# A change to a kernel

A Trainium2 kernel in Tile. Each change is traced through the code before it is run; then its result is given, and at the end why.

## The inputs

From the reference program:

~~~python
D_MODEL = 1024
BATCH = 1
SEQ = 256
DEPTH = 2
GRID_W = 64
CTX_LEN = 256
CONV_DIM = 512
CONV_WIDTH = 31
NA_HEADS = 8
NA_HEAD_DIM = 64
NA_DIM = NA_HEADS * NA_HEAD_DIM
NA_KH_MAX = 8
NA_KW = 16
C_HEADS = 16
C_KV_HEADS = 4
C_GROUP = C_HEADS // C_KV_HEADS
C_HEAD_DIM = 64
C_WINDOW = 128
C_BLOCK = 128
ROPE_BASE = 10000.0
N_GROUPS = 4
EXPERTS_PER_GROUP = 4
N_EXPERTS = N_GROUPS * EXPERTS_PER_GROUP
TOP_K = 2
D_EXPERT = 256
LN_EPS = 1e-5
NEG_INF = -1e30
kernel_name = 'hybrid_conv_natten_swa_hmoe_dit'
_drawn_inputs = setup_inputs
def setup_inputs(seed: int = 0) -> dict:
    key = jax.random.key(seed)
    ks = iter(jax.random.split(key, 32))
    f32 = jnp.float32
    n_even = (DEPTH + 1) // 2
    n_odd = DEPTH // 2
    beta = (8.0 * DEPTH) ** -0.25
    ab_cols = 2 * CONV_DIM + 3 * NA_DIM
    gqa_cols = (C_HEADS + 2 * C_KV_HEADS) * C_HEAD_DIM
    def nrm(shape, scale):
        return jax.random.normal(next(ks), shape, f32) * scale
    return {
        'x': nrm((BATCH, SEQ, D_MODEL), 1.0),
        'c': nrm((BATCH, D_MODEL), 1.0),
        'ctx': nrm((BATCH, CTX_LEN, D_MODEL), 1.0),
        'c_ctx': nrm((D_MODEL,), 1.0),
        'ada_w': nrm((DEPTH, D_MODEL, 6 * D_MODEL), 0.5 * D_MODEL ** -0.5),
        'ada_b': nrm((DEPTH, 6 * D_MODEL), 0.02),
        'ln_g': 1.0 + nrm((DEPTH, 2, D_MODEL), 0.02),
        'ln_b': nrm((DEPTH, 2, D_MODEL), 0.02),
        'ab_w_in': nrm((n_even, D_MODEL, ab_cols), D_MODEL ** -0.5),
        'ab_b_in': nrm((n_even, ab_cols), 0.02),
        'conv_w': nrm((n_even, CONV_WIDTH, CONV_DIM), CONV_WIDTH ** -0.5),
        'conv_b': nrm((n_even, CONV_DIM), 0.02),
        'conv_ln_g': 1.0 + nrm((n_even, CONV_DIM), 0.02),
        'conv_ln_b': nrm((n_even, CONV_DIM), 0.02),
        'na_rpb': nrm((n_even, NA_HEADS, 2 * NA_KH_MAX - 1, 2 * NA_KW - 1), 0.1),
        'ab_w_out': nrm((n_even, CONV_DIM + NA_DIM, D_MODEL), beta * (CONV_DIM + NA_DIM) ** -0.5),
        'ab_b_out': nrm((n_even, D_MODEL), 0.02),
        'gqa_w_in': nrm((n_odd, D_MODEL, gqa_cols), D_MODEL ** -0.5),
        'gqa_sink': nrm((n_odd, C_HEADS), 0.5),
        'gqa_w_out': nrm((n_odd, C_HEADS * C_HEAD_DIM, D_MODEL), beta * (C_HEADS * C_HEAD_DIM) ** -0.5),
        'router_group': nrm((DEPTH, D_MODEL, N_GROUPS), D_MODEL ** -0.5),
        'router_expert': nrm((DEPTH, D_MODEL, N_EXPERTS), D_MODEL ** -0.5),
        'exp_w_gate': nrm((DEPTH, N_EXPERTS, D_MODEL, D_EXPERT), D_MODEL ** -0.5),
        'exp_w_up': nrm((DEPTH, N_EXPERTS, D_MODEL, D_EXPERT), D_MODEL ** -0.5),
        'exp_w_down': nrm((DEPTH, N_EXPERTS, D_EXPERT, D_MODEL), beta * D_EXPERT ** -0.5),
    }
def setup_inputs(seed=0):
    import zlib
    import numpy as np
    out = dict(_drawn_inputs(seed))
    spreads = {}
    factors = {'ctx': 5.114,
     'ada_b': 6.403,
     'ab_b_in': 8.0,
     'conv_b': 8.0,
     'conv_ln_g': 52.905,
     'conv_ln_b': 51.701,
     'na_rpb': 64.0,
     'ab_b_out': 8.0,
     'gqa_sink': 64.0}
    for name, (base, spread) in spreads.items():
        noise = np.random.default_rng([zlib.crc32(name.encode()), seed]).standard_normal(out[name].shape)
        drawn = base * np.exp(spread * noise) if base else spread * noise
        out[name] = jnp.asarray(drawn.astype(out[name].dtype))
    for name, factor in factors.items():
        out[name] = (out[name] * factor).astype(out[name].dtype)
    return out
~~~

## The kernel

This version passes the check below. Parts that the changes do not touch are left out, as marked.

~~~python
from contextlib import ExitStack, contextmanager
from itertools import chain
import numpy as np
import concourse.bass as bass
import concourse.bacc as bacc
import concourse.tile as tile
from concourse import mybir
from concourse.bass_utils import run_bass_kernel_spmd
F32 = mybir.dt.float32
F32R = mybir.dt.float32r
BF = mybir.dt.bfloat16
I32 = mybir.dt.int32
AF = mybir.ActivationFunctionType
OP = mybir.AluOpType
# ... lines 15 to 40 left out
TAIL0 = 2
# ... lines 42 to 59 left out
    after = {}
# ... lines 61 to 102 left out
def plan1():
# ... lines 104 to 110 left out
    at = {}
    for x, c in ORDER1:
        at[x, c] = n
# ... lines 114 to 124 left out
    for u, e in enumerate(map(experts, UNITS)):
# ... lines 126 to 130 left out
        for f in range(2):
            lo = ("DVE", .6) if u == N - 1 else ("POOL", 1.25)
# ... lines 133 to 169 left out
    at = {}
    for x, c in ORDER0:
        at[x, c] = n
# ... lines 173 to 217 left out
class Kern:
    def __init__(self, ctx, tc, d, out):
        self.tc, self.nc, self.d, self.out = tc, tc.nc, d, out
        self.C = ctx.enter_context(tc.tile_pool(name="consts", bufs=1))
# ... lines 222 to 230 left out
        self.tiles = {}
        self.issued = 0
        self.after = {}
# ... lines 234 to 237 left out
        self.wq = []
        self.limit = 1 << 30
        self.W = None
# ... lines 241 to 250 left out
        self.W = old
# ... lines 252 to 292 left out
    def take(self, i=None):
        t, self.held = self.tiles.pop(min(self.tiles) if i is None else i)
        return t
    def release(self, held=None):
        held = held or self.held
        if self.lent or held[0] is self.raw:
            self.free.append(held)
        self.pump()
    def part(self, name):
        self.turn[name] ^= 1
        return self.wsp.tile([128, 2048], F32R, name=f"{name}{self.turn[name]}")
    def split(self, pool=False, n=1, bufs=None, low=False):
        w = self.take()
        h, l = bufs or (self.part("wh"), self.part("wl"))
        for i in range(n):
            s = slice(i * 2048 // n, (i + 1) * 2048 // n)
            if pool:
                self.nc.gpsimd.tensor_scalar(h[:, s], w[:, s], 1.0, 0.0, op0=OP.mult, op1=OP.add)
            else:
                self.nc.scalar.copy(h[:, s], w[:, s])
            (self.nc.gpsimd if pool or low else self.nc.vector).tensor_tensor(l[:, s], w[:, s], h[:, s].bitcast(F32), op=OP.subtract)
        self.release()
        return h, l
    def split_steps(self, n):
        w, held = self.take(), self.held
# ... lines 318 to 336 left out
    def pv(self):
        return self.ps.tile([128, 512], F32, name="pv", bufs=1)
    def aux(self):
        return self.ps.tile([128, 512], F32, name="aux", bufs=1)
# ... lines 341 to 344 left out
    def rowload(self, pool, name, src, n, bufs=1):
# ... lines 346 to 348 left out
    def load_consts(self):
# ... lines 350 to 358 left out
        self.ident = self.cb[:, C_ID:C_ID + 128]
# ... lines 360 to 366 left out
        self.rout = P.tile([128, 2, 8, 32], F32, name="rout")
# ... lines 368 to 431 left out
    def row_mod(self, p, g, j0, c, h):
        r = 32 * (j0 + h) + c
        self.nc.tensor.matmul(p, self.ident[:, r:r + 1].to_broadcast([128, 128]), self.adar[g], start=True, stop=True)
# ... lines 435 to 452 left out
    def table(self, f):
        self.nc.scalar.activation(self.C.tile([128, 1], F32, name="tab"), self.ident[:, 0:1], f)
    def transposes(self, src, k0, p=None):
        p = self.tp() if p is None else p
        for k in range(4):
            self.nc.tensor.transpose(p[:, k * 128:(k + 1) * 128], src[:, (k0 + k) * 128:(k0 + k + 1) * 128], self.ident)
        return p
    def hl_from(self, h, l, src, bias=None):
        if bias is None:
            self.nc.scalar.copy(h, src)
            self.nc.vector.tensor_tensor(l, src, h.bitcast(F32), op=OP.subtract)
        else:
            self.nc.scalar.activation(h, src, AF.Identity, bias=bias)
            self.nc.vector.scalar_tensor_tensor(l, src, bias, h.bitcast(F32), op0=OP.add, op1=OP.subtract)
    def inproj0(self, M, bo):
        nc, d, W = self.nc, self.d, self.W
# ... lines 469 to 485 left out
        w, held = self.take(), self.held
        nxt = self.part("wh"), self.part("wl")
        def cut(i):
            s = slice(i * 512, i * 512 + 512)
            nc.scalar.copy(nxt[0][:, s], w[:, s])
            nc.gpsimd.tensor_tensor(nxt[1][:, s], w[:, s], nxt[0][:, s].bitcast(F32), op=OP.subtract)
        lo = None
        for kt in range(8):
# ... lines 494 to 499 left out
            nc.scalar.copy(uh[:, kt], u)
            if lo:
                lo()
            lo = lambda kt=kt, u=u: nc.vector.tensor_tensor(ul[:, kt], u, uh[:, kt].bitcast(F32), op=OP.subtract)
        lo()
        self.release(held)
# ... lines 506 to 509 left out
        def conv(i):
# ... lines 511 to 516 left out
            for t in range(31):
                self.bgq.append(lambda t=t: tap(t))
# ... lines 519 to 533 left out
        parts = [nxt, self.split()]
        for c in range(8):
# ... lines 536 to 541 left out
            if c == 0:
# ... lines 543 to 546 left out
                nc.scalar.dma_start(self.rout, d["rout"])
# ... lines 548 to 552 left out
            parts.append(self.split())
            self.bg(TAPS_IN[c])
        pv = [self.mm() for _ in range(4)]
        for half in range(2):
            w = parts[8 + half]
            for t in range(4):
                for k in range(4):
                    kt = half * 4 + k
                    sl, ts = slice(k * 512, k * 512 + 512), slice(t * 128, t * 128 + 128)
                    self.mm3(pv[t], (uh[:, kt, ts], ul[:, kt, ts]), (w[0][:, sl], w[1][:, sl]), kt == 0, kt == 7)
            self.ada(ADA_IN[8 + half])
            self.bg(TAPS_IN[8 + half])
        for t in range(4):
            nc.scalar.copy(v[:, t, :], pv[t])
        return qT, kT, v, acc
    def attend(self, jobs, scores, vap, out, pa=None, sinks=None, hook=None):
        nc, W = self.nc, self.W
        S, P, T, R = {}, {}, {}, {}
# ... lines 571 to 573 left out
        def exps(i):
# ... lines 575 to 580 left out
            P[i] = pa[i % 4] if pa else W.tile([128, 512], F32, name="pexp", bufs=5)
# ... lines 582 to 591 left out
        def flip(i):
# ... lines 593 to 595 left out
            for k in range(nk // 128):
                nc.tensor.transpose(t[:, k * 128:(k + 1) * 128], p[:, k * 128:(k + 1) * 128], self.ident)
            T[i] = W.tile([128, 512], F32, name="pT", bufs=4)
            nc.scalar.copy(T[i][:, :nk], t[:, :nk])
        def pv(j):
            nk = jobs[j][2]
            po = self.pv()
            for k in range(nk // 128):
                for s in range(2):
                    nc.tensor.matmul(po[64 * s:64 * s + 64, :128], vap(jobs[j + s], k),
                                     T[j + s][:, k * 128:(k + 1) * 128], start=(k == 0),
                                     stop=(k == nk // 128 - 1), skip_group_check=True)
            del T[j], T[j + 1]
            return lambda: out(jobs[j], po)
        for i in range(n + 5):
# ... lines 611 to 621 left out
            if i % 2 and 0 <= i - 5 < n:
                done = pv(i - 5)
# ... lines 624 to 627 left out
    def attn0(self, M, bo, qT, kT, v, acc):
        nc, d, W = self.nc, self.d, self.W
# ... lines 630 to 634 left out
        def load_rp():
            hp = len(rp)
            rp.append(ra[:, hp % 2])
# ... lines 638 to 665 left out
        def hook(i):
            if i in WO_AT0:
                wo.append(self.split_steps(8))
# ... lines 669 to 675 left out
            if i > 32:
                banks.append(self.mm())
                nc.scalar.copy(banks[-1], bo[:, 0:512])
# ... lines 679 to 683 left out
        def cstats(t):
            p = self.tp()
            for i in range(4):
                nc.tensor.transpose(p[:, i * 128:(i + 1) * 128], acc[:, i, t // 2, t % 2 * 128:t % 2 * 128 + 128],
                                    self.ident)
# ... lines 689 to 691 left out
            nc.scalar.copy(cn[t], p)
            nc.vector.bn_stats(cst[:, t], p)
            nc.vector.bn_aggr(cmv[:, t], cst[:, t])
        def conv_ln():
# ... lines 696 to 704 left out
            for i in range(4):
                p = self.tp()
                for t in range(4):
                    nc.tensor.transpose(p[:, t * 128:(t + 1) * 128], cn[t][:, i * 128:(i + 1) * 128], self.ident)
# ... lines 709 to 712 left out
        for t in range(4):
            self.bgq.append(lambda t=t: cstats(t))
# ... lines 715 to 718 left out
    def outproj(self, l, cath, catl, tiles, order, base, hook=None, bias=None, banks=None):
        nc, T = self.nc, len(tiles)
        st, ends = {}, {}
        def bank(h):
            p = self.mm()
            if bias is not None:
                nc.scalar.copy(p, bias[:, h * 512:h * 512 + 512])
# ... lines 726 to 759 left out
        for n, g in enumerate(order[:2]):
            w = self.wq.pop(0)
# ... lines 762 to 768 left out
            if n == 0:
                self.wq.append(self.split())
                self.wq.append(self.split(bufs=[self.area(i, [2048], F32R) for i in ((0, 1) if l else (0, 2))], low=l == 0))
        name = {x: f"{x}{i}" for x, i in self.turn.items()}
        if l == 0:
            *steps, td, lg = self.tokens(tiles)
        else:
            self.lend_parts(len(self.stream), *(f"{x}{i ^ 1}" for x, i in self.turn.items()))
# ... lines 777 to 779 left out
        w = self.wq
        self.wq = []
# ... lines 782 to 814 left out
        if l:
            assert self.issued == self.at1[LENT1]
            self.free.append((self.hl, "H1", self.issued + 1))
# ... lines 818 to 823 left out
        parts = [*name.values(), *(f"{x}{i}" for x, i in self.turn.items())]
# ... lines 825 to 844 left out
    def logits(self, p, w, x):
        for kt in range(8):
            j = 32 * (kt % 4)
            self.nc.tensor.matmul(p[j:j + 32, :x(kt).shape[1]], w[:, kt], x(kt), start=(kt < 4), stop=(kt > 3),
                                  skip_group_check=True)
    def four(self, p):
        return p[:, 128:256].rearrange("p (j n) -> p n j", j=4)[:, 0:20]
    def tokens1(self):
        nc, W, P = self.nc, self.W, self.nc.gpsimd
        gb = self.affine(1)
        lg = self.C.tile([128, 2, 20], F32, name="lg")
        R = W.tile([128, 512], F32, name="pexp", bufs=5)
        R, self.lgt = R[:, :256].rearrange("p (k n) -> p k n", k=8), R[:, 256:].rearrange("p (t n) -> p t n", t=2)
        nc.vector.tensor_tensor(R, self.rout[:, 1], gb[:, 0, :, 1:2].to_broadcast([128, 8, 32]), op=OP.mult)
        td = [[], []]
        q = self.pv()
        self.logits(q, self.rout[:, 1], lambda kt: gb[:, 1, kt, 1:2])
# ... lines 862 to 868 left out
        def token(E, t, h):
            n = self.nt(2 + t)
            s = slice(h * 512, h * 512 + 512)
            x[t, h] = self.C.tile([128, 512], F32, name=("rope", "ada4")[h]) if t else W.tile([128, 512], F32, name="pexp", bufs=5)
# ... lines 873 to 879 left out
        def whole(t):
            nc.vector.tensor_scalar(lT[t], q[t][:, :128], cv, None, op0=OP.add)
            nc.tensor.transpose(q[t][:, 128:256], lT[t], self.ident)
# ... lines 883 to 885 left out
        def high(t, h):
            s = slice(h * 512, h * 512 + 512)
            nc.scalar.copy(td[0][t][:, s], x[t, h])
        def low(t, h):
            s = slice(h * 512, h * 512 + 512)
            nc.vector.tensor_tensor(td[1][t][:, s], x[t, h], td[0][t][:, s].bitcast(F32), op=OP.subtract)
        def first():
            p = turn(0)
            for h in range(2):
                nc.scalar.copy(x[0][h], p[h])
            for h in range(2):
                list(token(P, 0, h))
            q.append(self.pv())
            logits(0)
            self.m5p = [self.row_mod(self.mm(), 4, 2, 1, h) for h in range(2)]
        def second():
# ... lines 902 to 909 left out
            for h in range(2):
                nc.scalar.copy(x[1][h], p[h])
# ... lines 912 to 916 left out
            q.append(self.aux())
# ... lines 918 to 927 left out
        return first, second, td, lg
    def rows_1(self):
        nc, P = self.nc, self.nc.gpsimd
        self.gb1 = self.area(4, [2, 1024])
        for i, name in enumerate(("ln_g", "ln_b")):
# ... lines 933 to 935 left out
        for h in range(2):
            s = slice(h * 512, h * 512 + 512)
            x = self.W.tile([128, 512], F32, name="pexp", bufs=5)
# ... lines 939 to 942 left out
    def tokens(self, tiles):
        nc, C = self.nc, self.C
# ... lines 945 to 947 left out
        tT = self.part("wh").bitcast(F32).rearrange("p (a k n) -> p a k n", a=2, k=8)
        td = self.dram.tile([T * 128, 1024], F32, name="td")
        tr = self.part("wl").bitcast(F32).rearrange("p (a n) -> p a n", a=2)
# ... lines 951 to 964 left out
        def back(t):
            x = tT[:, t % 2]
            p = self.pv()
            self.logits(p, self.rout[:, l], lambda kt: x[:, kt])
            yield
            lT = self.W.tile([128, 512], F32, name="pT", bufs=4)[:, :128]
            nc.scalar.copy(lT, p[:, :128])
            q = [self.mm(), self.mm()]
            for h in range(2):
                for k in range(4):
                    nc.tensor.transpose(q[h][:, k * 128:(k + 1) * 128], x[:, 4 * h + k], self.ident)
                if h == 0:
                    nc.tensor.transpose(p[:, 128:256], lT, self.ident)
            tt = tr[:, t % 2]
            def copies():
                nc.scalar.copy(tt[:, 0:512], q[0])
                (nc.scalar.copy if t > 1 else nc.vector.tensor_copy)(tt[:, 512:1024], q[1])
# ... lines 982 to 1019 left out
    def front(self, lg, O, M, T):
        nc, V, tl = self.nc, self.nc.vector, self.small
        pr = self.pv()
        nc.tensor.matmul(pr[:, :T * 16], self.tri, M.rearrange("p t e -> p (t e)"), start=True, stop=False,
                         skip_group_check=True)
        for t in range(T - 1):
            n = T - 1 - t
            nc.tensor.matmul(pr[:, (t + 1) * 16:T * 16].rearrange("p (t e) -> p t e", e=16), self.ones,
                             M[:, t:t + 1, :].to_broadcast([128, n, 16]), start=False, stop=(t == T - 2),
                             skip_group_check=True)
        for t in range(T):
            nc.tensor.matmul(pr[:, 128:144], self.ones, M[:, t], start=(t == 0), stop=(t == T - 1),
                             skip_group_check=True)
        R = pr[:, :T * 16].rearrange("p (t e) -> p t e", e=16)
        def weights():
# ... lines 1035 to 1038 left out
            V.tensor_tensor(dg, g4, gm[:, :, None].to_broadcast([128, T, 4]), op=OP.subtract)
# ... lines 1040 to 1044 left out
            V.tensor_tensor(ew, el[:, 1], el[:, 0], op=OP.subtract)
# ... lines 1046 to 1049 left out
            wt = tl("wt", [2, T])
            V.scalar_tensor_tensor(wt[:, 0], ew, 1.0, gp, op0=OP.add, op1=OP.mult)
            V.reciprocal(wt[:, 0], wt[:, 0])
            V.tensor_tensor(wt[:, 1], wt[:, 0], ew, op=OP.mult)
            yield wt
        weights = weights()
        return R, pr[:, 128:144], lambda: next(weights)
    def rank_key(self, pcnt, R, M, T, tl, key0):
# ... lines 1058 to 1066 left out
        V.tensor_tensor(c2, by(key, 0), by(key, 1), op=OP.is_gt)
        V.reduce_sum(posn, c2, axis=AX.X)
        V.tensor_tensor(c2, by(posn, 0), by(e16, 1), op=OP.is_equal)
        V.tensor_tensor(c2, c2, by(e16, 0), op=OP.mult)
        V.reduce_sum(perm, c2, axis=AX.X)
        V.tensor_copy(pi, perm)
        def room(tab):
# ... lines 1074 to 1079 left out
            V.tensor_tensor(left, cnt, left, op=OP.subtract)
# ... lines 1081 to 1089 left out
    def route(self, lg):
        nc, W, C, V = self.nc, self.W, self.C, self.nc.vector
# ... lines 1092 to 1100 left out
        rt = dict(idx=idx, dst=dst, O=O, cs=tl("cs", [E]))
# ... lines 1102 to 1105 left out
        def make(s, mask, n):
            for k in range(2):
                nc.scalar.mul(B[:, k, 0, :, :n], mask[:, k], cb[:, C_PID:C_PID + 1])
                V.tensor_tensor(B[:, k, 1, :, :n], mask[:, k], tau[:, :, None].to_broadcast([128, T, n]), op=OP.mult)
                nc.scalar.copy(B[:, k, 3, :, :n], mask[:, k])
                if k:
                    nc.scalar.copy(B[:, k, 2, :, :n], mask[:, k])
# ... lines 1113 to 1128 left out
        def late():
# ... lines 1130 to 1157 left out
            rt["wt"] = weights()
# ... lines 1159 to 1177 left out
    def gate_up(self, p, x, w, k):
        n = len(w)
        for kt in (2 * k, 2 * k + 1):
            for j, w_j in enumerate(w):
                r = slice(128 // n * j, 128 // n * (j + 1))
                self.nc.tensor.matmul(p[r], x(kt)[:, r], w_j[:, kt % 4 * 512:kt % 4 * 512 + 512], start=(kt == 0),
                                      stop=(kt == 7), skip_group_check=True)
    def h_t(self, h, p):
        for k in range(2):
            self.nc.tensor.transpose(p[:, k * 128:(k + 1) * 128], h[:, k * 128:(k + 1) * 128], self.ident)
        yield
        hT = self.W.tile([128, 2, 128], F32, name="hT", bufs=2)
        self.nc.scalar.copy(hT, p[:, :256].rearrange("p (k s) -> p k s", k=2))
        yield hT
    def down(self, p, hT, w, f):
        n = len(w)
        for k in range(2):
            o = k * 1024 + f * 512
            for j, w_j in enumerate(w):
                s = slice(128 // n * j, 128 // n * (j + 1))
                self.nc.tensor.matmul(p[s], hT[:, k, s], w_j[:, o:o + 512], start=(k == 0), stop=(k == 1),
                                      skip_group_check=True)
    def moe(self, td, rt, m5base, m5rows, consts):
        nc, W, V = self.nc, self.W, self.nc.vector
        S, N = 512, len(UNITS0)
# ... lines 1203 to 1206 left out
        def chunks(d, u, c):
            e = UNITS0[u]
            for x in experts(e):
                if (x, c) not in d:
                    d[x, c] = self.take(self.at0[x, c]), self.held
            w = [d[x, c][0] for x in e]
            def give():
                for x in experts(e):
                    if last(x)(u):
                        self.release(d.pop((x, c))[1])
# ... lines 1217 to 1223 left out
        def tr(u, h):
# ... lines 1225 to 1228 left out
            (V.tensor_copy if h else nc.scalar.copy)(X[u][:, 4 * h:4 * h + 4], p)
            yield
        def mm(u, k):
            if k == 0:
                P[u] = self.pv() if u % 2 else self.aux()
# ... lines 1234 to 1245 left out
            for x in self.h_t(hs.pop(u), self.mm()):
                hT[u] = x
                yield
        def rows(u):
            ys[u] = m5rows(rt["cs"][:, u:u + 1], self.last[u][0] if u in self.last else None)
            yield
        def down(u, f):
            w, give = chunks(dw, u, 2)
            p = self.mm()
            self.down(p, hT[u], w, f)
            if f:
                give()
            yield
            if u == N - 1:
                end.append(p)
                if f == 0:
# ... lines 1262 to 1271 stand in the diff
                V.tensor_tensor(ys[u][:, s], p, ys[u][:, s], op=OP.mult)
            yield
        def scatter(u):
            self.scatter(yd, ys.pop(u), rt["dst"][:, u:u + 1], S, st)
            yield
        def turn(u):
            (b, held), o = self.borrow(), W.tile([128, 2, 4, 128], F32, name="rgb")
            self.last[u] = b[:, :1024], b[:, 1024:1536], held
            slot, mask = rt["last"]
            w = self.C.tile([128, 2, 4], F32, name="wlast")
            V.tensor_tensor(w, rt["wt"], mask[:, :, :, u], op=OP.mult)
            for k in range(2):
                for t in range(4):
                    i = V.tensor_scalar(o[:, k, t], self.cb[:, C_IOTA:C_IOTA + 128], slot[:, k, t:t + 1], w[:, k, t:t + 1],
# ... lines 1286 to 1291 stand in the diff
                self.limit = self.end0
                self.pump()
            yield
            p = self.mm()
            for t in range(4):
                for k in range(2):
                    nc.tensor.matmul(p[:, t * 128:t * 128 + 128], o[:, k, t], self.ident, start=(k == 0), stop=(k == 1),
                                     skip_group_check=True)
            yield
            nc.scalar.copy(self.last[u][1], p)
            yield
        def loads(t):
            self.join_load(yd, t)
            if t in (1, 3):
                self.limit = self.end0 + (2 if t > 1 else 1)
                self.pump()
# ... lines 1308 to 1330 left out
    def scatter(self, yd, y, dst, S, st=None):
        i = self.nc.gpsimd.indirect_dma_start(out=yd[:, :], out_offset=bass.IndirectOffsetOnAxis(ap=dst, axis=0),
                                              in_=y, in_offset=None, bounds_check=2 * S - 1, oob_is_err=False)
        if st is not None:
            for o in st:
                self.tc.declare_no_dep(i.ins, o.ins, reason="rows of other tokens")
            st.append(i)
    def overflow(self, T, S, td, rt, m5rows):
        nc, tc, W, V = self.nc, self.tc, self.W, self.nc.vector
        some = nc.values_load(rt["xi"][0:1, 16:17], min_val=0, max_val=16 * T)
        with tc.If(some > 0):
            for e in range(16):
                n = nc.values_load(rt["xi"][0:1, e:e + 1], min_val=0, max_val=T)
                with tc.If(n > 0):
                    ws = [r[0].tile([128, 2048], F32, name=r[1]) for r in self.free[:3]]
                    for i, w in enumerate(ws):
# ... lines 1347 to 1349 left out
                    wt = W.tile([128, 2, T], F32, name="ovw")
                    V.tensor_tensor(wt, rt["wt"], rt["O"][:, :, :, e], op=OP.mult)
                    V.tensor_tensor(wt[:, 0], wt[:, 0], wt[:, 1], op=OP.add)
                    with tc.For_i(0, n, 1):
                        V.tensor_scalar(ov, ov, -128.0, None, op0=OP.add)
                        p = self.pv()
# ... lines 1356 to 1364 left out
                        for h in range(2):
                            nc.scalar.copy(x[:, 4 * h:4 * h + 4], self.transposes(xg, 4 * h).rearrange("p (k s) -> p k s", k=4))
                        V.tensor_scalar(f[:, 0], f[:, 0], 256.0, None, op0=OP.is_ge)
                        p = self.aux()
# ... lines 1369 to 1373 left out
                        *_, hT = self.h_t(sl, self.pv())
# ... lines 1375 to 1382 left out
                        for t in range(T):
                            V.tensor_scalar(c[:, 0, t], self.cb[:, C_IOTA:C_IOTA + 128], ov[:, t:t + 1], wt[:, 0, t:t + 1],
                                            op0=OP.is_equal, op1=OP.mult)
                            nc.tensor.transpose(p[:, t * 128:t * 128 + 128], c[:, 0, t], self.ident)
                        nc.scalar.copy(c[:, 1], p.rearrange("p (t n) -> p t n", t=T))
# ... lines 1388 to 1394 left out
        W, V = self.W, self.nc.vector
# ... lines 1396 to 1403 left out
    def route1(self, lg, m5):
        nc, W, V = self.nc, self.W, self.nc.vector
# ... lines 1406 to 1410 left out
        for h in range(2):
            nc.scalar.copy(m5[:, h * 512:h * 512 + 512], self.m5p[h])
        tw = tl("tw", [T, 16, 2])
        nc.gpsimd.tensor_copy(tw[:, :, :, 0], cb[:, C_TOK:C_TOK + 2][:, :, None].to_broadcast([128, T, 16]))
        def onehot(a, b):
            G = self.C.tile([128, T, 256], F32R, name="rout")
# ... lines 1417 to 1457 left out
        V.tensor_tensor(pg, pos.rearrange("p k t -> p (k t)")[:, :, None].to_broadcast([128, 2 * T, 4]),
                        cb[:, C_G4:C_G4 + 4][:, None].to_broadcast([128, 2 * T, 4]), op=OP.subtract)
        def slots(g):
            return onehot(*([pg[:, k * T + t, g:g + 1] for t in range(T)] for k in range(2)))
        wt = weights()
        V.tensor_tensor(tmp[:, 0], is_p, wt[:, :, :, None].to_broadcast([128, 2, T, 16]), op=OP.mult)
        V.tensor_tensor(tw[:, :, :, 1], tmp[:, 0, 0], tmp[:, 0, 1], op=OP.add)
        tb = tl("tb", [len(UNITS), 2])
        rt = dict(slots=slots, O=O, tok=tb[:, :, 0], w=tb[:, :, 1], wt=wt)
        def table(G, u):
            p = self.tp()
            n, o = len(UNITS[u]), 128 * (u % 2)
            for j, e in enumerate(UNITS[u]):
                r = slice(128 // n * j, 128 // n * (j + 1))
                for t in range(T):
                    nc.tensor.matmul(p[r, 0:2], G[:, t, o + r.start:o + r.stop].bitcast(F32), tw[:, t, e], start=(t == 0),
                                     stop=(t == T - 1), skip_group_check=True)
            return p
        def copy(p, u):
            V.tensor_copy(tb[:, u], p[:, 0:2])
        def rest():
            rt["Rs"], rt["xi"] = room(cb[:, C_TAB + 16:C_TAB + 32])
        rt.update(table=table, copy=copy, rest=rest)
# ... lines 1481 to 1487 left out
    def moe1(self, td, route, m5):
        nc, W, V = self.nc, self.W, self.nc.vector
        iota = self.cb[:, C_IOTA + 1:C_IOTA + 257]
        acc = [[self.mm() for f in range(2)] for t in range(2)]
        X = [self.hl.tile([128, 8, 256], F32, name="H0")]
        N = len(UNITS)
        G = {0: next(route)}
        def rows(g, kt):
            n = min(256, 128 * (N - 2 * g))
            p = self.fetch(td, G[g], kt, n)
            if (g, kt) == (1, 0):
                X.append(self.hl.tile([128, 8, 256], F32, name="H1"))
            yield
            (nc.vector.tensor_copy if kt % 2 and g else nc.scalar.copy)(X[g % 2][:, kt, :n], p)
# ... lines 1502 to 1505 left out
        rt = next(route)
        self.table(AF.Silu)
        P, gu, hs, hT, dw, Cs, ys, gb = {}, {}, {}, {}, {}, {}, {}, []
        def mm(u, k):
            e = experts(UNITS[u])
            if k == 0:
                P[u] = self.aux()
            if k % 2 == 0:
                gu[u] = {x: (self.take(self.at1[x, k // 2]), self.held) for x in e}
            o = 128 * (u % 2)
            self.gate_up(P[u], lambda kt: X[u // 2 % 2][:, kt, o:o + 128], [gu[u][x][0] for x in UNITS[u]], k)
            if k % 2:
                for _, held in gu.pop(u).values():
                    self.release(held)
            yield
        def act(u):
            sl = W.tile([128, 256], F32, name="sl", bufs=2)
            nc.scalar.activation(sl, P[u][:, 0:256], AF.Silu)
            if u == N - 1:
                assert self.issued == len(self.stream)
                r = self.free.pop(0)
                gb.append(r[0].tile([128, 2, 1024], F32, name=r[1]))
                for i, name in enumerate(("ln_g", "ln_b")):
# ... lines 1529 to 1535 left out
        def h_t(u):
            for x in self.h_t(hs.pop(u), self.pv()):
# ... lines 1538 to 1540 left out
            Cs[u] = W.tile([128, 256], F32R, name="C", bufs=2)
            V.tensor_scalar(Cs[u], iota, rt["tok"][:, u:u + 1], None, op0=OP.is_equal)
            yield
        def down(u, f):
            if f == 0:
                dw[u] = {x: (self.take(self.at1[x, 2]), self.held) for x in experts(UNITS[u])}
            p = self.aux() if (u, f) == (N - 1, 1) else self.pv()
            self.down(p, hT[u], [dw[u][x][0] for x in UNITS[u]], f)
            if f:
                for _, held in dw.pop(u).values():
                    self.release(held)
# ... lines 1552 to 1556 left out
            hi = W.tile([128, 512], F32R, name="yh", bufs=2)
            nc.scalar.copy(hi, y)
            yield
            lo = W.tile([128, 512], F32R, name="yl", bufs=2)
            (V if u == N - 1 else nc.gpsimd).tensor_tensor(lo, y, hi.bitcast(F32), op=OP.subtract)
            ys[u, f] = hi, lo
            yield
        def comb(u, f):
            for i, y in enumerate(ys[u, f]):
                for t in range(2):
                    nc.tensor.matmul(acc[t][f], Cs[u][:, t * 128:t * 128 + 128], y, start=False,
                                     stop=(u == N - 1 and i == 1), skip_group_check=True)
            del ys[u, f]
            yield
# ... lines 1571 to 1573 left out
        def table(u):
            p = rt["table"](G[u // 2], u)
            yield
            rt["copy"](p, u)
# ... lines 1578 to 1591 left out
        kinds = dict(mm=mm, act=act, hT=h_t, C=onehot, down=down, comb=comb, slots=slots, table=table, rows=rows, rest=rest,
# ... lines 1593 to 1601 left out
    def overflow1(self, td, rt, m5, acc, end):
        nc, tc, W, V = self.nc, self.tc, self.W, self.nc.vector
        T = 2
        iota = self.cb[:, C_IOTA:C_IOTA + 256]
        some = nc.values_load(rt["xi"][0:1, 16:17], min_val=0, max_val=32)
        with tc.If(some > 0):
            for e in range(16):
                n = nc.values_load(rt["xi"][0:1, e:e + 1], min_val=0, max_val=2)
                with tc.If(n > 0):
                    ws = [r[0].tile([128, 2048], F32, name=r[1]) for r in self.free[:3]]
                    for i, w in enumerate(ws):
# ... lines 1613 to 1618 left out
                    V.tensor_tensor(we[:, :, 1], rt["O"][:, 0, :, e], rt["wt"][:, 0], op=OP.mult)
                    V.tensor_tensor(wk, rt["O"][:, 1, :, e], rt["wt"][:, 1], op=OP.mult)
                    V.tensor_tensor(we[:, :, 1], we[:, :, 1], wk, op=OP.add)
                    with tc.For_i(0, n, 1):
                        V.tensor_scalar(ov, ov, -128.0, None, op0=OP.add)
                        G = self.C.tile([128, T, 256], F32R, name="rout")
                        for t in range(T):
                            V.tensor_scalar(G[:, t, :128], iota[:, :128], ov[:, t:t + 1], None, op0=OP.is_equal)
                        X = self.hl.tile([128, 8, 256], F32, name="H0")
                        for kt in range(8):
                            (nc.scalar.copy if kt % 2 else V.tensor_copy)(X[:, kt, :128], self.fetch(td, G, kt, 128))
                        tb = self.pv()
# ... lines 1631 to 1634 left out
                        p = self.aux()
# ... lines 1636 to 1641 left out
                        *_, h = self.h_t(sl, self.pv())
                        C = W.tile([128, 256], F32R, name="C", bufs=2).bitcast(F32)
                        V.tensor_scalar(C, self.cb[:, C_IOTA + 1:C_IOTA + 257], tw[:, 0:1], None, op0=OP.is_equal)
                        for f in range(2):
# ... lines 1646 to 1651 left out
                            for t in range(T):
                                nc.tensor.matmul(acc[t][f], C[:, t * 128:t * 128 + 128], y, start=False, stop=True,
                                                 skip_group_check=True)
            end()
    def resid(self, l, tiles):
        nc = self.nc
        x = {}
        def load(h):
            x[h] = self.W.tile([128, 2, 512], F32, name="rgb")
            for i, name in enumerate(("ln_g", "ln_b")):
                a = self.d[name][l, 0, h * 512:h * 512 + 512]
                (nc.scalar if h else nc.gpsimd).dma_start(x[h][:, i], bass.AP(tensor=a.tensor, offset=a.offset, ap=[[0, 128], [1, 512]]))
        def step(h, row, first):
            if first:
# ... lines 1666 to 1670 left out
        for h in range(2):
            o += [lambda h=h, i=i, row=r: step(h, row, i == 0) for i, (_, r, _) in enumerate(tiles)]
            if h == 0:
                o.append(lambda: load(1))
        return o
    def join_load(self, yd, t):
        if t == 0:
            self.zs = {}
        self.zs[t] = z, _ = self.borrow()
        v = yd.rearrange("(k s) n -> s k n", k=2)
        for k in range(2):
            self.nc.sync.dma_start(z[:, k * 1024:(k + 1) * 1024], v[t * 128:(t + 1) * 128, k])
    def join_first(self, t, wt, pool):
        n, z, w = self.nt(t), self.zs[t][0][:, 0:1024], wt[:, 0, t:t + 1]
        if pool:
            self.nc.gpsimd.tensor_scalar(z, z, w, 0.0, op0=OP.mult, op1=OP.add)
            self.nc.gpsimd.tensor_tensor(n, n, z, op=OP.add)
        else:
            self.nc.vector.scalar_tensor_tensor(n, z, w, n, op0=OP.mult, op1=OP.add)
# ... lines 1690 to 1701 stand in the diff
        snk = self.rowload(C, "snk", self.d["sink"], 16)
        yield
        sng = C.tile([128, 16], F32, name="sng")
        nc.vector.tensor_scalar(sng, snk, -1.0, None, op0=OP.mult)
        mk = [C.tile([128, 128], BF, name=f"mk{i}") for i in range(2)]
        idb = C.tile([128, 128], BF, name="idb")
        nc.vector.tensor_copy(idb, self.ident)
        for i, o in enumerate((C_MA, C_MB)):
            nc.vector.tensor_copy(mk[i], self.cb[:, o:o + 128])
        self.sink = snk, sng, mk, idb
        yield
    def affine1(self):
        nc = self.nc
        self.gbu = gb = self.C.tile([128, 2, 8, 2], F32, name="gbt")
        for i in range(2):
            v = self.lnc[:, 0, 1, i]
            nc.vector.tensor_tensor(gb[:, i], self.mods[1][:, 1], v[:, :, None].to_broadcast([128, 8, 2]), op=OP.mult)
        nc.vector.tensor_tensor(gb[:, 1], gb[:, 1], self.mods[1][:, 0], op=OP.add)
    def u1(self, wt):
        nc, W = self.nc, self.W
# ... lines 1722 to 1737 left out
        def half(t, h):
            c, ts = t // 2, slice(t * 128, t * 128 + 128)
            p = self.transposes(self.nt(t), 4 * h)
            f = W.tile([128, 512], F32, name="pT", bufs=4).rearrange("p (k n) -> p k n", k=4)
            for k in range(4):
                kt = 4 * h + k
                q, a, b = p[:, k * 128:(k + 1) * 128], gb[:, 0, kt, c:c + 1], gb[:, 1, kt, c:c + 1]
                if t == 3 and h:
                    nc.vector.tensor_scalar(f[:, k], q, a, b, op0=OP.mult, op1=OP.add)
                else:
                    nc.scalar.activation(f[:, k], q, AF.Identity, bias=b, scale=a)
            yield
            hi = self.uh[h][:, :, ts]
            if t > 1:
                nc.gpsimd.tensor_scalar(hi, f, 1.0, 0.0, op0=OP.mult, op1=OP.add)
            else:
                nc.scalar.copy(hi, f)
            yield
            nc.vector.tensor_tensor(self.ul[h][:, :, ts], f, hi.bitcast(F32), op=OP.subtract)
# ... lines 1757 to 1774 stand in the diff
            next(a)
            if t < 3:
                rs = sums(t + 1)
            next(a)
            if t < 3:
# ... lines 1780 to 1791 stand in the diff
                next(b)
            if t:
                yield t - 1
        for *_, held in self.last.values():
            self.release(held)
        yield 3
        for held in self.held1:
            self.release(held)
    def inproj1(self, u1):
        nc, W, d = self.nc, self.W, self.d
        cos, sin = self.rope[:, 0], self.rope[:, 1]
        rpm = self.cb[:, C_RPM:C_RPM + 128]
        lat = slice(256, 512)
        v = self.area(4, [4, 256])
        def rope(dst, src, t2=None):
# ... lines 1807 to 1814 left out
        w = self.wq.pop(0)
        for t in u1:
# ... lines 1817 to 1823 left out
            nc.scalar.copy(v[:, t, :], p[:, :256])
# ... lines 1825 to 1831 left out
        def k_finish(i, s):
            r = W.tile([128, 512], F32, name="pT", bufs=4)[:, :256]
            list(rope(r, s[:, 256:512]))
            for gl in range(2):
                g = 2 * i + gl
                q, o = slice(64 * gl, 64 * gl + 64), slice(64 - 64 * gl, 128 - 64 * gl)
                for src, ks in ((s[q, 0:256], slice(0, 256)), (r[q], lat)):
                    nc.scalar.copy(kh[q, g, ks], src)
                    nc.scalar.copy(kh[o, g, ks], src)
                    for dst in (q, o):
                        nc.vector.tensor_tensor(kl[dst, g, ks], src, kh[q, g, ks].bitcast(F32), op=OP.subtract)
        def q_finish(i, s, r=None, t2=None):
            r = W.tile([128, 512], F32, name="pT", bufs=4)[:, :256] if r is None else r
            yield from rope(r, s, t2)
            for e in range(2):
                nc.scalar.copy(q2[i // 4][64 * e:64 * e + 64, i % 4, e], r[64 * e:64 * e + 64])
            yield
            for e in range(2):
                q, o = slice(64 * e, 64 * e + 64), slice(64 - 64 * e, 128 - 64 * e)
                z = q2[i // 4][:, i % 4, e]
                nc.vector.tensor_tensor(z[o], r[q], z[q].bitcast(F32), op=OP.subtract)
# ... lines 1853 to 1856 left out
        nxt = self.wq.pop(0)
        self.table(AF.Exp)
        steps = []
        for h in range(2):
            hs = slice(h * 512, h * 512 + 512)
            gb = self.nt(h).rearrange("p (i n) -> p i n", i=2)
            for i, name in enumerate(("ln_g", "ln_b")):
                a = d[name][0, 1, hs]
                nc.scalar.dma_start(gb[:, i], bass.AP(tensor=a.tensor, offset=a.offset, ap=[[0, 128], [1, 512]]))
            steps.append(lambda gb=gb: nc.gpsimd.tensor_scalar(gb, gb, ALPHA, 0.0, op0=OP.mult, op1=OP.add))
            for row in (2, 3):
                n = self.nt(row)[:, hs]
                for x, op in ((gb[:, 0], OP.mult), (gb[:, 1], OP.add)):
                    steps.append(lambda n=n, x=x, op=op: nc.gpsimd.tensor_tensor(n, n, x, op=op))
        pend, ends = None, []
        for c in range(5):
            w = nxt
            if c < 4:
                nxt = self.split(n=4)
            for e in range(2):
                i = 2 * (c - 1) + e
                p = proj(w, e * 128, slice(0, 512) if c == 0 else lat)
                if c < 4:
                    s = W.tile([128, 512], F32, name="pexp", bufs=5)
# ... lines 1881 to 1897 left out
                else:
                    ends.append(q_finish(i, s, r, t2))
        assert not steps
        return q2, kh, kl, v, chain(*ends)
    def attn1(self, q2, kh, kl, v, ends, m2):
        nc, W, d = self.nc, self.W, self.d
# ... lines 1904 to 1907 left out
        def scores(j):
# ... lines 1909 to 1912 left out
            nc.tensor.matmul(p, q, kh[:, g], start=True, stop=False, skip_group_check=True)
            nc.tensor.matmul(p, q, kl[:, g], start=False, stop=False, skip_group_check=True)
            o = 384 if qt == 0 else 256
            nc.tensor.matmul(p[:, o:o + 128], idb, mk[qt], start=False, stop=True, skip_group_check=True)
# ... lines 1917 to 1925 left out
        def hook(i):
# ... lines 1927 to 1930 left out
            if i in WO_AT:
                wo.append(self.split_steps(8))
# ... lines 1933 to 1936 left out
            if i >= 22:
                self.ada_flush()
                g, r = self.rows1
                for o, a, j, k in ((m2, 3, 0, 22), (g, 4, 0, 26), (r, 3, 2, 30)):
                    if i in (k, k + 2):
                        self.bcast_mod(o, a, j, 1, self.aux, 1.0 if o is g else None, [(i - k) // 2])
# ... lines 1943 to 1975 left out
    def mix1(self):
        nc, V = self.nc, self.nc.vector
        with self.phase("m1a"):
            a = self.inproj1(self.u1(self.rts[0]["wt"]))
# ... lines 1980 to 1991 left out
    def run(self):
# ... lines 1993 to 1996 left out
        def exp0(base):
# ... lines 1998 to 2002 left out
            for e, c in ORDER0:
                self.at0[e, c] = base + len(o)
                o.append(chunk(e, c))
            return o
        def exp1(base):
# ... lines 2008 to 2012 left out
            for e, c in ORDER1:
                self.at1[e, c] = base + len(o)
                o.append(chunk(e, c))
# ... lines 2016 to 2018 left out
        for i in range(10):
            st += ada[na:na + ADA_IN[i]]
            if i < 8:
                st.append(d["w0"][i + 2])
            na += ADA_IN[i]
        wo = [d["wo0"][i] for i in (1, 0, 2, 3)]
        for i in range(32):
            if i in WO_AT0:
                st.append(wo.pop(0))
# ... lines 2028 to 2035 left out
        for i, n in enumerate(ADA_IN1):
# ... lines 2037 to 2039 left out
        for i in range(32):
            if i in WO_AT:
                st.append(wo.pop(0))
# ... lines 2043 to 2055 left out
        with self.phase("e0") as W:
# ... lines 2057 to 2062 left out
            for h in range(2):
                a, b = (self.ident[:, r:r + 1] for r in (32 * (2 + h), 32 * (2 + h) + 1))
                nc.gpsimd.tensor_copy(one[:, h:h + 1], a)
                nc.gpsimd.tensor_tensor(one[:, 2 + h:3 + h], b, a, op=OP.subtract)
            def m5base(i):
# ... lines 2068 to 2071 left out
                nc.scalar.copy(o[:, h * 512:(h + 1) * 512], p)
# ... lines 2073 to 2079 left out
            w, held = self.take(), self.held
            b = [self.borrow(F32R, False) for _ in range(2)]
            (hi, lo), self.held1 = (t for t, _ in b), [r for _, r in b]
            nc.scalar.copy(hi, w)
            def split():
                nc.gpsimd.tensor_tensor(lo, w, hi.bitcast(F32), op=OP.subtract)
                self.release(held)
            self.wq, self.split1 = [(hi, lo)], split
            self.recall()
        with self.mixer():
            td, lg = self.mix1()
            with self.phase("e1") as W:
# ... lines 2092 to 2105 left out
                def centre(t, f):
                    s = slice(f * 512, f * 512 + 512)
                    V.scalar_tensor_tensor(self.nt(2 + t)[:, s], acc[t][f], mv[:, t, 0:1], gb[:, 0, s], op0=OP.subtract, op1=OP.mult)
# ... lines 2109 to 2131 left out
def _const_blob():
# ... lines 2133 to 2136 left out
    part = (i // 32) * 32 + (i % 32 + 16) % 32
    c[part, C_RPM + i] = 1.0
# ... lines 2139 to 2152 left out
    for l, o in enumerate((C_KEY, C_KEY1)):
# ... lines 2154 to 2157 left out
    for u, e in enumerate(UNITS):
# ... lines 2159 to 2162 left out
    for u, e in reversed(list(enumerate(UNITS0))):
        for j, x in reversed(list(enumerate(e))):
# ... lines 2165 to 2188 left out
def kernel(**inputs):
    a = {k: np.asarray(v) for k, v in inputs.items()}
# ... lines 2191 to 2200 left out
    rout = np.concatenate([a["router_group"], a["router_expert"], np.zeros((2, 1024, 12), f)], 2)
    gu = np.concatenate([a["exp_w_gate"], a["exp_w_up"]], 3).reshape(2, 16, 8, 128, 512).transpose(0, 1, 3, 2, 4)
    dn = a["exp_w_down"].reshape(2, 16, 2, 128, 1024).transpose(0, 1, 3, 2, 4)
    ins = dict(
# ... lines 2205 to 2207 left out
        rpb=_rpb_tiles(a["na_rpb"][0]), rout=rout.reshape(2, 8, 128, 32).transpose(2, 0, 1, 3),
# ... lines 2209 to 2213 left out
    ins = {k: np.ascontiguousarray(v, dtype=f) for k, v in ins.items()}
    nc = bacc.Bacc("TRN2", target_bir_lowering=False, num_devices=1)
    d = {k: nc.dram_tensor(k, v.shape, F32, kind="ExternalInput").ap() for k, v in ins.items()}
# ... lines 2217 to 2220 left out
~~~

## The check

Each version is built for the chip and then run in the instruction-level simulator with its race detector on. The run must end, and the outputs must be finite and agree with the reference within bounds. A version can fail by a data race, a semaphore race, a deadlock, NaN or inf, wrong values, a read of memory that it has not written, or a refusal by the build. The simulator fills memory that was never written with NaN and refuses most reads of bytes that still belong to an earlier tile. Tile gives a tile its slot at its first write; tiles of one tag take their slots in the order in which the code first writes them, while other ready work may be reordered; a deadlock over slots is found when the kernel is built.

## Change 1, to the kernel above

~~~diff
--- before.py
+++ after.py
@@ -1262,10 +1262,10 @@
                     yield
                     return
                 self.first = [self.mm() for h in range(2)]
+                self.join(0, self.first)
                 for i in range(TAIL0 - 1):
                     self.comb(0, i, self.first)
                 self.overflow(4, S, td, rt, m5rows)
-                self.join_first(0, rt["wt"], False)
                 self.join_first(1, rt["wt"], True)
             for f, p in enumerate(end) if u == N - 1 else ((f, p),):
                 s = slice(f * 512, f * 512 + 512)
@@ -1286,6 +1286,7 @@
                                         op0=OP.is_equal, op1=OP.mult)
             if u == N - 2:
                 self.affine1()
+                self.join_weights(rt["wt"])
             if u == N - 1:
                 for k in range(1, 3):
                     self.after[self.end0 - k] = i.ins.name
@@ -1690,12 +1691,24 @@
     def comb(self, t, i, p):
         y, c, _ = list(self.last.values())[i]
         for h in range(2):
-            self.nc.tensor.matmul(p[h], c[:, t * 128:t * 128 + 128], y[:, h * 512:h * 512 + 512], start=(i == 0),
-                                  stop=(i == TAIL0 - 1), skip_group_check=True)
+            self.nc.tensor.matmul(p[h], c[:, t * 128:t * 128 + 128], y[:, h * 512:h * 512 + 512],
+                                  start=(i == 0 and t not in self.joins), stop=(i == TAIL0 - 1), skip_group_check=True)
         return p
+    def join_weights(self, wt):
+        d = self.C.tile([128, 4, 128], F32, name="rout")
+        self.joins = {0: ((0, d[:, 0]), (1, d[:, 1])), 1: ((1, d[:, 2]),), 2: ((1, d[:, 3]),)}
+        for t, js in self.joins.items():
+            for k, x in js:
+                self.nc.vector.tensor_scalar(x, self.ident, wt[:, k, t:t + 1], None, op0=OP.mult)
+    def join(self, t, p):
+        for i, (k, x) in enumerate(self.joins[t]):
+            for h in range(2):
+                o = k * 1024 + h * 512
+                self.nc.tensor.matmul(p[h], x, self.zs[t][0][:, o:o + 512], start=(i == 0), stop=False, skip_group_check=True)
     def join_second(self, t, wt):
         n, (z, held) = self.nt(t), self.zs.pop(t)
-        self.nc.vector.scalar_tensor_tensor(n, z[:, 1024:2048], wt[:, 1, t:t + 1], n, op0=OP.mult, op1=OP.add)
+        if t not in self.joins:
+            self.nc.vector.scalar_tensor_tensor(n, z[:, 1024:2048], wt[:, 1, t:t + 1], n, op0=OP.mult, op1=OP.add)
         self.release(held)
     def attn1_consts(self):
         nc, C = self.nc, self.C
@@ -1757,18 +1770,23 @@
             yield
         def comb(t, p):
             ps[t] = p
+            if t in self.joins:
+                self.join(t, p)
             for i in range(TAIL0):
                 self.comb(t, i, p)
         ps = {0: self.comb(0, TAIL0 - 1, self.first)}
         comb(1, [self.mm(), self.mm()])
-        comb(2, [self.pv(), self.aux()])
         self.join_second(0, wt)
+        w, held = self.take(), self.held
+        lo, hi = self.part("wh"), self.part("wl")
+        nc.scalar.copy(hi, w)
         norm(0, sums(0))
-        self.join_second(1, wt)
         self.split1()
         for t in range(2, 4):
             self.join_first(t, wt, True)
-        self.wq.append(self.split(pool=True))
+        nc.gpsimd.tensor_tensor(lo, w, hi.bitcast(F32), op=OP.subtract)
+        self.release(held)
+        self.wq.append((hi, lo))
         lo = []
         for t in range(4):
             a, b = half(t, 0), half(t, 1)
@@ -1780,12 +1798,15 @@
                 norm(t + 1, rs)
             if t:
                 next(lo.pop())
-            if t < 2:
-                self.join_second(t + 2, wt)
             next(b)
             next(b)
             if t == 0:
+                comb(2, [self.pv(), self.aux()])
+                self.join_second(1, wt)
+            if t == 1:
                 comb(3, [self.mm(), self.mm()])
+                self.join_second(2, wt)
+                self.join_second(3, wt)
             next(a)
             lo.append(b)
             if t == 3:
~~~

### Trace

1. The hunks in order.
- Hunk 1, `moe.down` at u = N-1, f = 1: adds `self.join(0, self.first)` on two `mm` PSUM tiles; removes `self.join_first(0, rt["wt"], False)`.
- Hunk 2, `turn`: calls `join_weights` at u = N-2.
- Hunk 3: `comb` drops `start` for t in `joins`; `join_weights` writes a [128, 4, 128] F32 tile under tag "rout" in pool C; `join` multiplies diagonals into `zs[t]`; `join_second` skips its VectorE add for t in `joins`.
- Hunk 4, `u1`: the local `comb` calls `join`; `comb(2)` and `join_second(1)` leave the prologue; `split(pool=True)` becomes a take, a ScalarE copy and a later GpSimd subtract, with "wh" and "wl" swapped.
- Hunk 5: `comb(2)`, `comb(3)` and `join_second(1..3)` move into trips t = 0 and t = 1.

2. Arithmetic per tile. The old code adds wt0·z0 through `join_first` and wt1·z1 through `join_second`. `x = ident * wt[:, k, t]` is diagonal, so `matmul(p[h], x, z[:, o:o+512])` gives wt[token]·z. Tile 0: `joins[0]` holds k = 0 and 1, `join_first(0)` is gone and `join_second(0)` skips. Tiles 1 and 2: k = 0 by `join_first(..., True)`, k = 1 by `join`. Tile 3: not in `joins`, both old adds remain. Each term appears once. Offsets o are 0, 512, 1024, 1536, inside the 2048 columns. `sums`, which consumes `ps[t]`, is left out.

3. PSUM flags. Tile 0: `join` i = 0 starts each bank, i = 1 adds; `comb(0, 0)` has `start=(i == 0 and t not in self.joins)` false; `comb(0, 1)` stops. Tiles 1 and 2: the single join matmul starts. Tile 3: `comb` i = 0 starts. Each `p[h]` is a full [128, 512] bank with one starting matmul, issued first, and the Trainium skill, "TensorE: Matmul & The Clock Gate", states that matmuls start and finish in program order. `self.joins` is set at u = N-2, before any `comb` printed.

4. Legality. Both matmul operands are F32 in SBUF (`borrow()` without F32R), output 512 columns, 128 partitions. The `tensor_scalar` with a [128, 1] pointer has the form already valid for VectorE. The hi copy and lo subtract repeat the dtypes of `split`.

5. Is `zs[0]` loaded before `join(0)`? The removed `join_first(0)` read `self.zs[0]` three lines later, and `join_second(0)` read the upper half. Between the new and old positions stand only `comb` and `overflow`. Whether `loads(0)` is traced before this point is settled by that adjacency: no `yield` lies between. The name exists and `join_load` writes both halves.

6. The move across `overflow`. The old reads of `zs[0]` came after `self.overflow(...)`; the new one comes before. If the overflow block changes `zs[0]` in place, tile 0 would miss it, but only on inputs that overflow. The printed lines build `c`, a one-hot scaled by `wt`, transposed for `T` tiles, which points to an add into the residual rather than into `zs`. Lines 1388 to 1394 are left out. A second question: the block runs with `self.first` open; that held before too, since `comb(0, 0)` preceded it. The block's printed PSUM tiles are `pv` and `aux`.

7. Tag "rout". The F32 tile `self.rout` is [128, 2, 8, 32], 512 values or 2048 bytes a partition; the new tile is 512 values, 2048 bytes; `G` in `onehot` is [128, 2, 256], also 2048 bytes. No growth if they share a slot. Pool C has `bufs=1`. The question is whether `self.rout` is still read after the new tile is written. `tokens1` holds `nc.vector.tensor_tensor(R, self.rout[:, 1], ...)` and `self.logits(q, self.rout[:, 1], ...)`. `tokens1` belongs to layer 1's output projection, after `mix1` runs `u1`.

8. Do the two share a tag? `load_consts` writes `self.rout = P.tile(..., name="rout")`; what `P` is there is left out. `onehot` uses `self.C.tile(..., name="rout")` in `route1`, after `tokens1`, with a size matching exactly, and `token` borrows "rope" and "ada4" from C the same way. A tile that must live from `inproj0` to `tokens1` in a function loading constants, with its name reused in C once dead, reads as `P` being pool C. That is an inference from printed lines, and a strong one.

9. Following it through. `self.rout` is first written by `nc.scalar.dma_start(self.rout, d["rout"])` in `inproj0` and takes the one slot. Its release depends on all its accessors, including the reads in `tokens1`. The new tile `d` needs that slot at its first write in `turn(N-2)`. That write waits for the release. The release waits for the `tokens1` reads of `self.rout[:, 1]`.

10. Can those reads run early and free the slot? The product `R` needs `self.rout[:, 1]` and `gb = self.affine(1)`; `logits(q, ...)` needs the same `gb`. Neither reads tokens, so data alone might allow them to go early. But they write tiles with tags in code order: `R` is tag "pexp" of `W`, `q` is `self.pv()` with `bufs=1`. The tile `q` must be first written after every earlier "pv" tile, among them `comb(2, [self.pv(), self.aux()])` in `u1`. That tile's first write is `join(2, p)`, whose stationary operand is `d[:, 3]`. So `d` waits for the "rout" slot, the slot waits for `logits(q, self.rout[:, 1], ...)`, `q` waits for the "pv" tile of `comb(2)`, and that waits for `d`. The cycle is closed, on every schedule, and a deadlock over slots is found at build.

11. The swapped parts. `lo, hi = self.part("wh"), self.part("wl")` toggles both turns once, as `split` did. Both are [128, 2048] F32R; `wq` receives `(hi, lo)` in the expected order. Earlier holders of these tags, such as `tr` under "wl", are ordered by slot release. `held` is captured at the take and released after the subtract.

12. The reordered loop. `norm(1, rs)` in t = 0 needs `ps[1]`, made in the prologue. `sums(2)` at t = 1 needs `ps[2]`, made at the end of t = 0; `sums(3)` at t = 2 needs `ps[3]` and `join_second(3)`, both in t = 1. `join_second(1)` follows `join(1)`, `join_second(2)` follows `join(2)`, and `join_first(2..3)` precede the pops. No missing key. `join_first(t)` on GpSimd writes `z[:, 0:1024]` while `join` reads 1024 to 2048 for t = 1, 2; tile 0 has no `join_first`.

13. Weighing. The arithmetic, flags and loop order close. The overflow order in step 6 is at most a possible wrong value at run time. The slot cycle of steps 9 and 10 arises when the kernel is built and ranks first; it rests on `P` being pool C. Were `P` another pool, the version would be expected to pass. The forecast is a deadlock over the "rout" slot.

Verdict before the run: it deadlocks (chance of passing: 22 in 100).

### Result

The version deadlocked.

~~~text
DeadlockException: Deadlock detected!
Tile rout_3386 (needed by I-3387, InstTensorScalarPtr from kernel.py::1702) is waiting for a slot of tag 'rout' (without tag= or offset=, a tile's tag is its name) of pool 'consts' (bufs=1); all of that tag's slots are held by rout_96.
If the tiles on a line above must be live at the same time, raise bufs= for their tag or give some of them another tag.
  line 2239, in kernel: with tile.TileContext(nc) as tc, ExitStack() as ctx:
~~~

## Trying a fix

Steps 9 and 10 of the trace found this fault. `rout_3386` is the tile `d` of `join_weights`; `rout_96` is likely `self.rout`, which confirms the pool 'consts' with bufs=1. A repair must supply diagonals without a new "rout" tile; the dead layer-0 half `self.rout[:, 0]` holds two.

~~~diff
--- before.py
+++ after.py
@@ -1287,5 +1287,5 @@
             if u == N - 2:
                 self.affine1()
-                self.join_weights(rt["wt"])
+                self.join_weights(rt["wt"], (0,))
             if u == N - 1:
                 for k in range(1, 3):
@@ -1695,9 +1695,10 @@
                                   start=(i == 0 and t not in self.joins), stop=(i == TAIL0 - 1), skip_group_check=True)
         return p
-    def join_weights(self, wt):
-        d = self.C.tile([128, 4, 128], F32, name="rout")
-        self.joins = {0: ((0, d[:, 0]), (1, d[:, 1])), 1: ((1, d[:, 2]),), 2: ((1, d[:, 3]),)}
-        for t, js in self.joins.items():
-            for k, x in js:
+    def join_weights(self, wt, ts):
+        d = self.rout[:, 0].rearrange("p k n -> p (k n)")
+        a, b = d[:, 0:128], d[:, 128:256]
+        self.joins = {0: ((0, a), (1, b)), 1: ((1, a),), 2: ((1, b),)}
+        for t in ts:
+            for k, x in self.joins[t]:
                 self.nc.vector.tensor_scalar(x, self.ident, wt[:, k, t:t + 1], None, op0=OP.mult)
     def join(self, t, p):
@@ -1776,4 +1777,5 @@
                 self.comb(t, i, p)
         ps = {0: self.comb(0, TAIL0 - 1, self.first)}
+        self.join_weights(wt, (1, 2))
         comb(1, [self.mm(), self.mm()])
         self.join_second(0, wt)
~~~

No new tile or byte is needed. Tile 0's two diagonals fill the 256 values of `self.rout[:, 0]`; after `join(0)` the same halves take those of tiles 1 and 2, and Tile orders each overwrite after the matmuls that read it. `self.rout[:, 1]` stays intact for `tokens1`. The risks are a left-out late reader of half 0, or a second slot cycle among the moved PSUM tiles or swapped parts, hidden until now. Chance of passing: 77 in 100.

The patched version passed the check.

The pass confirms that the "rout" collision was the fault and that no second slot cycle lay behind it; the patched version was not run on a chip. The patch cures it: no tile of that name is wanted while `self.rout` is live. It gives up early diagonals for tiles 1 and 2, whose overwrites now wait for `join(0, self.first)`. That no left-out line reads `self.rout[:, 0]` later was a guess that the pass supports.

## Why change 1 failed

Without `tag=` or `offset=` a tile's tag is its name, as the message says, and with `bufs=1` a second tile of that tag gets the slot only after the last use of the first. Before the change the kernel kept to this: it reuses "rout" for `G` in `onehot`, but in `route1`, after `mix1` and so after the reads in `tokens1`. The message names the waiting tile and the slot's holder but not the chain between them, so the loop through "pv" is a likely one, not a named one.

On a chip. The build stops while the instructions are being ordered, so no program exists and nothing reaches a chip.

The trace in hindsight. Steps 7 to 10 decided it. Two details were false, and neither bears on the deadlock: step 6 lists the overflow block's printed PSUM tiles as `pv` and `aux`, but `self.transposes(xg, 4 * h)` there also takes one from `self.tp()`; and in step 5 the removed `join_first(0)` stood four lines after the place of the new call, not three. Step 8 rested on a left-out line, inferring that `P` is pool C; the message confirms that the holder sits in 'consts'. The loop of step 10 is consistent with the code but not named by the message. Steps 2, 6 and 12 rested on the left-out `sums` and overflow lines. The doubt of step 6, `join(0)` ahead of `overflow`, stands unchanged in the patched version; its pass settles it only if these inputs enter that block, which no run shows.

To carry over. When a change allocates a tile under an existing name in a `bufs=1` pool, find every use of the tile that holds that name. If the tag has only that one slot and one of them can come only after the new tile's first write, for instance through data or through the slots of another tag, the build deadlocks.
